# A change to a kernel

A Trainium2 kernel in Tile. Each change is traced through the code before it is run; then its result is given, and at the end why.

## The inputs

From the reference program:

~~~python
D_MODEL = 1024
BATCH = 1
SEQ = 256
DEPTH = 2
GRID_W = 64
CTX_LEN = 256
HEAD_DIM = 64
ROPE_THETA = 10000.0
A_HEADS = 6
A_KV_HEADS = 2
B_CH = 256
CONV_W = 31
C_HEADS = 6
C_KV_HEADS = 2
WINDOW = 128
BLOCK = 128
A_Q = A_HEADS * HEAD_DIM
A_KV = A_KV_HEADS * HEAD_DIM
C_Q = C_HEADS * HEAD_DIM
C_KV = C_KV_HEADS * HEAD_DIM
D_MIX = A_Q + B_CH + C_Q
D_IN = A_Q + 2 * A_KV + 2 * B_CH + C_Q + 2 * C_KV
N_GROUPS = 4
EXPERTS_PER_GROUP = 8
N_EXPERTS = N_GROUPS * EXPERTS_PER_GROUP
TOP_K = 2
D_EXPERT = 512
MOE_CHUNK = 256
N_MOD = 6
EPS = 1e-6
ATTN_SCALE = HEAD_DIM ** -0.5
kernel_name = "hymba_diffusion_hybrid_hmoe"
_drawn_inputs = setup_inputs
def setup_inputs(seed: int = 0) -> dict:
    key = jax.random.key(seed)
    ks = jax.random.split(key, 32)
    f32 = jnp.float32
    def nrm(k, shape, scale):
        return jax.random.normal(k, shape, f32) * scale
    D = D_MODEL
    return {
        "x": nrm(ks[0], (BATCH, SEQ, D), 1.0),
        "c": nrm(ks[1], (BATCH, D), 1.0),
        "ctx": nrm(ks[2], (BATCH, CTX_LEN, D), 1.0),
        "c_ctx": nrm(ks[3], (D,), 1.0),
        "norm1_g": 1.0 + nrm(ks[4], (DEPTH, D), 0.05),
        "norm2_g": 1.0 + nrm(ks[5], (DEPTH, D), 0.05),
        "w_mod": nrm(ks[6], (DEPTH, D, N_MOD * D), 0.5 * D ** -0.5),
        "b_mod": nrm(ks[7], (DEPTH, N_MOD * D), 0.02),
        "w_in": nrm(ks[8], (DEPTH, D, D_IN), D ** -0.5),
        "q_norm_g": 1.0 + nrm(ks[9], (DEPTH, HEAD_DIM), 0.05),
        "k_norm_g": 1.0 + nrm(ks[10], (DEPTH, HEAD_DIM), 0.05),
        "conv_w": nrm(ks[11], (DEPTH, CONV_W, 1, B_CH), CONV_W ** -0.5),
        "conv_b": nrm(ks[12], (DEPTH, B_CH), 0.02),
        "conv_ln_g": 1.0 + nrm(ks[13], (DEPTH, B_CH), 0.05),
        "conv_ln_b": nrm(ks[14], (DEPTH, B_CH), 0.02),
        "sink": nrm(ks[15], (DEPTH, C_HEADS), 0.5),
        "w_out": nrm(ks[16], (DEPTH, D_MIX, D), D_MIX ** -0.5),
        "w_group": nrm(ks[17], (DEPTH, D, N_GROUPS), D ** -0.5),
        "b_group": nrm(ks[18], (DEPTH, N_GROUPS), 0.01),
        "w_expert": nrm(ks[19], (DEPTH, D, N_EXPERTS), D ** -0.5),
        "b_expert": nrm(ks[20], (DEPTH, N_EXPERTS), 0.01),
        "w_gate": nrm(ks[21], (DEPTH, N_EXPERTS, D, D_EXPERT), D ** -0.5),
        "w_up": nrm(ks[22], (DEPTH, N_EXPERTS, D, D_EXPERT), D ** -0.5),
        "w_down": nrm(ks[23], (DEPTH, N_EXPERTS, D_EXPERT, D), D_EXPERT ** -0.5),
        "final_g": 1.0 + nrm(ks[24], (D,), 0.05),
    }
def setup_inputs(seed=0):
    import zlib
    import numpy as np
    out = dict(_drawn_inputs(seed))
    spreads = {}
    factors = {'norm1_g': 4.501,
     'q_norm_g': 8.0,
     'k_norm_g': 8.0,
     'conv_b': 7.155,
     'conv_ln_g': 4.529,
     'conv_ln_b': 8.0,
     'sink': 8.0,
     'b_group': 5.672,
     'b_expert': 5.447}
    for name, (base, spread) in spreads.items():
        noise = np.random.default_rng([zlib.crc32(name.encode()), seed]).standard_normal(out[name].shape)
        drawn = base * np.exp(spread * noise) if base else spread * noise
        out[name] = __import__('jax').numpy.asarray(drawn.astype(out[name].dtype))
    for name, factor in factors.items():
        out[name] = (out[name] * factor).astype(out[name].dtype)
    return out
~~~

## The kernel

This version passes the check below. Parts that the changes do not touch are left out, as marked.

~~~python
from contextlib import ExitStack
import numpy as np
import concourse.bass as bass
import concourse.tile as tile
from concourse import mybir
from concourse.bass import ds
from concourse._compat import with_exitstack
F32 = mybir.dt.float32
F32R = mybir.dt.float32r
BF = mybir.dt.bfloat16
I32 = mybir.dt.int32
AF = mybir.ActivationFunctionType
OP = mybir.AluOpType
# ... lines 14 to 16 left out
D = 1024
KC = D // 128
SEQ = 256
DEPTH = 2
# ... lines 21 to 30 left out
def trunk(ctx: ExitStack, tc: tile.TileContext, t_in, rope, out, cfg):
    nc = tc.nc
    pe, ve, sc, gp, sp = nc.tensor, nc.vector, nc.scalar, nc.gpsimd, nc.sync
    (x_d, c_d, ctx_d, cctx_d, n1_d, n2_d, wmod_d, bmod_d, win_d, qg_d, kg_d, cw_d, cb_d, lg_d, lb_d,
     sink_d, wout_d, wgrp_d, bgrp_d, wexp_d, bexp_d, wgate_d, wup_d, wdown_d, fg_d) = t_in
    ring = ctx.enter_context(tc.tile_pool(name="ring", bufs=1))
    per = ctx.enter_context(tc.tile_pool(name="per", bufs=1))
    sm = ctx.enter_context(tc.tile_pool(name="sm", bufs=2))
    rt = ctx.enter_context(tc.tile_pool(name="rt", bufs=1))
# ... lines 40 to 42 left out
    ps1 = ctx.enter_context(tc.tile_pool(name="ps1", bufs=4, space=PSUM))
    ctx.enter_context(tc.manual_schedule(engines={ET.SP}))
    def K4(name, shape=(128, 1024), dt=F32):
        return k4.tile(list(shape), dt, tag="k4", name=name)
# ... lines 47 to 55 left out
    def P2(name, dt=F32):
        return ps2.tile([128, 2, 512], dt, tag="p2", name=name)
    def P1(name, dt=F32):
        return ps1.tile([128, 512], dt, tag="p1", name=name)
    turn = [0]
    def slot(name):
        turn[0] += 1
        return ring.tile([128, 2048], F32, tag=f"ring{turn[0] % cfg['ring']}", name=name)
# ... lines 64 to 98 left out
    gp.iota(jp, pattern=[[1, 128]], base=0, channel_multiplier=-1)
    ident = per.tile([128, 128], F32, name="ident")
    ve.tensor_scalar(ident, jp, 0.0, None, op0=OP.is_equal)
    identr = per.tile([128, 128], F32R, name="identr")
    ve.tensor_copy(identr, ident)
    identb = per.tile([128, 128], BF, name="identb")
    ve.tensor_copy(identb, ident)
    tri = per.tile([128, 128], BF, name="tri")
    ve.tensor_scalar(tri, jp, 0.0, None, op0=OP.is_gt)
# ... lines 108 to 113 left out
    masks = per.tile([128, 2, 128], BF, name="masks")
# ... lines 115 to 117 left out
    gp.iota(i64i, pattern=[[1, 64]], base=1, channel_multiplier=0)
# ... lines 119 to 136 left out
    gp.iota(i16i, pattern=[[1, 16]], base=0, channel_multiplier=0)
# ... lines 138 to 157 left out
    for r, src in ((0, cb_d), (4, lg_d), (8, lb_d)):
# ... lines 159 to 164 left out
        gp.dma_start(t, bass.AP(tensor=src.tensor, offset=src.offset, ap=[[0, 128], [1, n]]))
# ... lines 166 to 177 left out
        sc.activation(sm.tile([128, 1], F32, name="warm"), after[:, 0:1], AF.Sqrt, scale=0.0)
# ... lines 179 to 190 left out
    xT = per.tile([128, KC, 512], F32, name="xT")
    ssq0 = per.tile([128, 4], F32, name="ssq0")
    for i in range(4):
        scr = K4("sqs")
        sc.activation(scr, xtok[i], AF.Square, accum_out=ssq0[:, i:i + 1])
# ... lines 196 to 198 left out
        dst = xT[:, :, 128 * i:128 * i + 128]
        src = pt.rearrange("p a (b f) -> p (a b) f", f=128)
# ... lines 201 to 216 left out
    def mod_load(l, m, c0, nc, load=load_k):
        f = 128 * nc
        nr = (1024 if load is load_k4 else 2048) // f * 128
        ws = [load(wmod_d[l][nr * a:nr * a + nr, 1024 * m + 128 * c0:1024 * m + 128 * c0 + f], "wm") for a in range(D // nr)]
# ... lines 221 to 273 left out
        ve.tensor_tensor(u, r, r, op=OP.mult)
        ve.scalar_tensor_tensor(u, u, -0.5, v, op0=OP.mult, op1=OP.mult)
        ve.scalar_tensor_tensor(r, u, 1.5, r, op0=OP.add, op1=OP.mult)
# ... lines 277 to 280 left out
    def modulate(l, r):
# ... lines 282 to 285 left out
        hs, ls = [], []
# ... lines 287 to 308 left out
    def split_w(w, n, name, tag="w", eng=None):
        h = K2(name + "h", (128, n), F32R, tag)
        sc.copy(h, w)
        lo = K2(name + "l", (128, n), F32R, tag)
        (eng or cfg_eng("wl")).tensor_tensor(lo, w, h.bitcast(F32), op=OP.subtract)
        return h, lo
# ... lines 315 to 354 left out
        ve.tensor_tensor(dst, t1, t2, op=OP.add)
# ... lines 356 to 367 left out
    def layer(l):
        last = l == DEPTH - 1
        NT = 2 if last else 4
# ... lines 371 to 380 left out
        h_mul, h_scale, h_shift, hH, hL = modulate(l, r1)
# ... lines 382 to 384 left out
        def load_kv(j):
            if j % 2 == 0:
                wkv.append(slot("wkv").rearrange("p (k f) -> p k f", f=512))
            rows = w[256 * j:256 * j + 256]
# ... lines 389 to 429 left out
        if l > 0:
            h_mul(0)
            h_scale(0)
            ws = Splits(wKV, 512)
# ... lines 434 to 445 left out
        def product_kv(k, wh, wl, tiles=range(4)):
# ... lines 447 to 451 left out
        order = ExitStack()
# ... lines 453 to 484 left out
        else:
            for k in range(KC):
# ... lines 487 to 490 left out
                product_kv(k, *ws.next())
        order.close()
# ... lines 493 to 496 left out
        V = K4("V", (128, 4, 256))
        kns = []
        for i in range(4):
            kv = pk[i].rearrange("p (g a f) -> p g a f", g=2, a=2)
            kn = K2("kn", (128, 4, 64))
            sc.copy(kn.rearrange("p (g h) d -> p g (h d)", g=2), kv[:, :, 0])
            sc.copy(V[:, i].rearrange("p (g f) -> p g f", g=2), kv[:, :, 1])
            kns.append(kn)
        todo_steps = []
        ca = K4("ca", (128, 2, 512))
        def tap(m, t):
            a = ca[:, m, :N].rearrange("p (s t) -> p s t", t=SEQ)
            g = gpad[:, m, :NS, t:t + SEQ]
            wt = cw[:, l, t, m:m + 1]
            if t == 0:
                ve.tensor_scalar(a, g, wt, vb[:, 2 * l + m:2 * l + m + 1], op0=OP.mult, op1=OP.add)
            else:
                ve.scalar_tensor_tensor(a, g, wt, a, op0=OP.mult, op1=OP.add)
# ... lines 515 to 519 left out
        def between(k):
            n = phase[0]
            with tc.manual_schedule(engines={ET.DVE}):
                for _ in range(cfg["st"][l][n][k]):
# ... lines 524 to 528 left out
        def project_q(g):
            if g == 0:
                t2 = [P2("pq") for _ in range(NS)]
                pq = [t2[i // 2][:, i % 2, 0:384] for i in range(NT)]
            else:
                pq = [P1("pq")[:, 0:384] for i in range(NT)]
            wQ = load_1024(w[:, 1152 * g:1152 * g + 384], "wq")
            ws = Splits(wQ, 384)
            for k in range(KC):
                wh, wl = ws.next()
                for i in range(NT):
                    for n, (ww, hh) in enumerate(passes(k, wh, wl)):
                        pe.matmul(pq[i], hh(k, 128 * i, 128), ww, start=k == 0 and n == 0, stop=k == KC - 1 and n == 2)
                between(k)
            return pq
        kH = [K4("kH", (128, 2, 512), F32R) for _ in range(2)]
        kL = [K4("kL", (128, 2, 512), F32R) for _ in range(2)]
        def key_rstd():
            r = head_rstd([kn[:, 0:2] for kn in kns], 2, "rk")
            for i in range(4):
                kn = kns[i]
                ve.tensor_tensor(kn[:, 0:2], kn[:, 0:2], r[:, i, :, None].to_broadcast([128, 2, 64]), op=OP.mult)
                gp.tensor_tensor(kn[:, 0:2], kn[:, 0:2], gqk[:, l, 1, None, :].to_broadcast([128, 2, 64]), op=OP.mult)
        def key_tile(i, two=False):
# ... lines 553 to 558 left out
            sc.copy(tH, kb)
            ve.tensor_tensor(tL, kb, tH.bitcast(F32), op=OP.subtract)
            pt2 = P2("pkt", F32R) if two else None
            for n, (src, dst) in enumerate(((tH, kH), (tL, kL))):
                pt = pt2[:, n] if two else P1("pkt", F32R)
                for h in range(4):
                    pe.transpose(pt[:, 128 * h:128 * h + 128], src[:, h].rearrange("p a d -> p (a d)"), identr)
                for g in range(2):
                    sc.copy(dst[g][:, :, 128 * i:128 * i + 128],
                            pt[:, 256 * g:256 * g + 256].bitcast(F32).rearrange("p (h t) -> p h t", h=2))
        pqs, q0 = [], []
        dsts = [[K4("qT", (128, 2, 512), F32R) for _ in range(3)] for _ in range(2)]
        qT = [lambda h, c0, n=128, dst=dst: dst[h // 2][:, h % 2, c0:c0 + n] for dst in dsts]
        def query_rstd():
            r = head_rstd(q0, 6, f"rq{NT}")
            for i in range(NT):
                ve.tensor_tensor(q0[i], q0[i], r[:, i, :, None].to_broadcast([128, 6, 64]), op=OP.mult)
                gp.tensor_tensor(q0[i], q0[i], gqk[:, l, 0, None, :].to_broadcast([128, 6, 64]), op=OP.mult)
        def query_tile(g, i, two=False):
# ... lines 578 to 582 left out
            pt2 = P2("pqt", F32R).rearrange("p a b -> p (a b)") if two else None
            for a, nh in ((0, 4), (4, 2)):
                t = K2("tq", (128, nh, 2, 64), F32R)
                v = src[:, a:a + nh]
                sc.copy(t[:, :, 0], v)
                ve.tensor_tensor(t[:, :, 1], v, t[:, :, 0].bitcast(F32), op=OP.subtract)
                pt = pt2[:, 128 * a:128 * a + 128 * nh] if two else P1("pqt", F32R)
                for h in range(nh):
                    pe.transpose(pt[:, 128 * h:128 * h + 128], t[:, h].rearrange("p a d -> p (a d)"), identr)
                for h in range(0, nh, 2):
                    sc.copy(dsts[g][(a + h) // 2][:, :, 128 * i:128 * i + 128],
                            pt[:, 128 * h:128 * h + 256].bitcast(F32).rearrange("p (h t) -> p h t", h=2))
        def gated_unit():
            if l == 0:
                pu = P2("pu")
                parts = [split_u(k, 1) for k in range(2)]
                for k in range(KC):
                    if k + 2 < KC:
# ... lines 601 to 605 left out
            ws = Splits(load_1024(w[:, 640:1152], "wU"), 512)
            pu = P2("pu")
            pu = [pu[:, o // 2, N * (o % 2):N * (o % 2) + N] for o in range(4)]
            for k in range(KC):
                wh, wl = ws.next()
                for o in range(4):
                    for n, (ww, hh) in enumerate(passes(k, wh, wl)):
                        pe.matmul(pu[o], ww[:, 128 * o:128 * o + 128], hh(k, 0, N), start=k == 0 and n == 0 and o % 2 == 0,
                                  stop=k == KC - 1 and n == 2 and o % 2 == 1)
# ... lines 615 to 617 left out
        def first_queries():
            pqs.append(project_q(0))
            for i in range(NT):
                qn = K2("qn", (128, 6, 64))
                sc.copy(qn, heads_of(pqs[0][i]))
                q0.append(qn)
            todo_steps.extend([query_rstd] + [lambda i=i: query_tile(0, i, phase[0] == 2) for i in range(NT)])
        todo_steps += [key_rstd] + [lambda i=i: key_tile(i, phase[0] == 2) for i in range(4)]
        for f in (gated_unit, first_queries) if cfg["u1"][l] else (first_queries, gated_unit):
# ... lines 627 to 632 left out
        def conv_norm():
            p = P1("cm")
# ... lines 635 to 637 left out
            for m in range(2):
                ve.tensor_tensor(ca[:, m, :N], ca[:, m, :N], p[:, :N], op=OP.subtract)
# ... lines 640 to 645 left out
            pr = P1("cr")
            row_bcast(pr, r, NT)
            for m in range(2):
# ... lines 649 to 652 left out
                sc.copy(cH[:, m, :N], y[:, :N])
                ve.tensor_tensor(cL[:, m, :N], y[:, :N], cH[:, m, :N].bitcast(F32), op=OP.subtract)
            sqrt_table(y)
        cH = K4("cH", (128, 2, 512), F32R)
        cL = K4("cL", (128, 2, 512), F32R)
        def unit(g, j, i):
            nb = 1 if i < 2 else 2
            S = P2("S")
            for b in range(nb):
                for h in range(2):
                    q = qT[g](3 * h + j, 128 * (i + b))
                    masked = g == 1 and i < 2
                    o, ks = (S[:, h, :], slice(0, 512)) if i < 2 else (S[:, h, 256 * b:256 * b + 256], slice(256, 512))
                    pe.matmul(o, q, kH[g][:, h, ks], start=True, stop=False)
                    pe.matmul(o, q, kL[g][:, h, ks], start=False, stop=not masked)
                    if masked:
                        pe.matmul(S[:, h, 128 - 128 * i:256 - 128 * i], identb, masks[:, i], start=False, stop=True)
# ... lines 670 to 679 left out
            P = K4("P", (128, 2, 512))
# ... lines 681 to 687 left out
            if g == 1:
                es = sm.tile([128, 4], F32, name="es")[:, :n]
                ve.tensor_tensor(es.rearrange("p (h b) -> p h b", b=nb), nm.rearrange("p (h b) -> p h b", b=nb), ns,
                                 op=OP.subtract)
# ... lines 692 to 695 left out
            PT = K4("PT", (128, 2, 512))
            for h in range(2):
                pt = P1("pT")
                for kt in range(4):
                    pe.transpose(pt[:, 128 * kt:128 * kt + 128], P[:, h, 128 * kt:128 * kt + 128], ident)
                (sc.copy if h else ve.tensor_copy)(PT[:, h], pt)
            po = P1("po")
# ... lines 703 to 709 left out
            for b in range(nb):
                for h in range(2):
                    pe.matmul(po[64 * h:64 * h + 64, 256 + 128 * b:384 + 128 * b],
                              rl[:, h * nb + b:h * nb + b + 1].to_broadcast([128, 64]), ident, start=True, stop=True)
            nq = 128 * nb
            rs = K2("ars", (128, nq), tag="a")
            sc.copy(rs, po[:, 256:256 + nq])
            ve.tensor_tensor(rs, po[:, 0:nq], rs, op=OP.mult)
            mh = qT[g](j, 128 * i, nq)
            sc.copy(mh, rs)
            ve.tensor_tensor(qT[g](3 + j, 128 * i, nq), rs, mh.bitcast(F32), op=OP.subtract)
        conv(len(taps))
        n = 0
        for g in range(2):
            for j in range(3):
                for i in range(2 if last else 3):
# ... lines 726 to 738 left out
        def chunked(a):
            return a.rearrange("t (a p k) -> t a k p", a=2, k=4)
        def bcast_row(m, s, name, of=lambda a: a):
            t = K4(name)
            p = P2(name)
            for k in range(KC):
                pe.transpose(p[:, k // 4, (k % 4) * 128:(k % 4) * 128 + 128],
                             mod[l][:, m, k, s:s + 1].to_broadcast([128, 128]), ident)
            t_ = t if of is not chunked else t.rearrange("t (a k p) -> t a k p", a=2, k=4)
            sc.copy(t_, of(p.rearrange("p a b -> p (a b)")))
            return t
        def router_bias():
            p = P1("pcb")
            for k in range(KC):
                pe.matmul(p[0:2, :64], mod[l][:, 3, k, :], wr[:, k, :], start=k == 0, stop=k == KC - 1)
            c2 = sm.tile([2, 64], F32, name="c2")
            sc.copy(c2, p[0:2, :64])
            cb = rt.tile([128, 2, 36], F32, name="cb")
            for s in range(NS):
                pe.matmul(p[:, 128 * s + 128:128 * s + 192], ident[0:2, s:s + 1].to_broadcast([2, 128]), c2, start=True, stop=True)
            ve.tensor_tensor(cb[:, :NS], p[:, 128:128 + 128 * NS].rearrange("p (s e) -> p s e", s=NS)[:, :, 0:36],
                             rb[:, l, None, :].to_broadcast([128, NS, 36]), op=OP.add)
            return cb
        uT = []
# ... lines 763 to 779 stand in the diff
            for n, (ww, mm) in enumerate(((w[0], mh), (w[0], ml), (w[1], mh))):
                pe.matmul(po, ww[:, 128 * o4:128 * o4 + 128], mm, start=c == order[0] and n == 0, stop=c == order[-1] and n == 2)
        NB = NT // 2
        nn = 128 * NB
        U = lambda k, c0, n: uT[k // 2][:, k % 2, c0:c0 + n]
        sq_ = {}
        def residual(o, po):
            for s in range(NS):
                sl = slice(256 * s, 256 * s + 256)
                ve.scalar_tensor_tensor(xT[:, o, sl], po[:, sl], mod[l][:, 2, o, s:s + 1], xT[:, o, sl], op0=OP.mult, op1=OP.add)
            q = sq_[o] = square(o, N)
            if 0 < o < KC - 2:
                gp.tensor_tensor(sq_[0][:, :N], sq_[0][:, :N], q[:, :N], op=OP.add)
            if o % 2 == 0:
                uT.append(K4("uT", (128, 2, 512)))
            for s in range(NS):
                sl = slice(256 * s, 256 * s + 256)
                sc.activation(uT[-1][:, o % 2, sl], xT[:, o, sl], AF.Identity, scale=amod[l][:, 1, o, s:s + 1])
        def logits(k):
# ... lines 799 to 805 stand in the diff
            return (wgate_d, wup_d)[m][l, 2 * pr + e][512 * a:512 * a + 512].rearrange("(p k) f -> p k f", k=4)
        def down(a, e, pr):
            return wdown_d[l, 2 * pr + e][256 * a:256 * a + 256].rearrange("(p k) d -> p k d", k=2)
        def down_half(h, e, pr):
            return [wdown_d[l, 2 * pr + e][256 * a:256 * a + 256, 512 * h:512 * h + 512].rearrange("(p k) d -> p k d", k=2)
# ... lines 811 to 814 left out
        def preload():
            key = keys.pop(0)
            pre[key] = load_rows(weights_of(*key), "wp")
        def preload_k4():
            key = keys.pop(0)
            src = weights_of(*key)
            n = src.shape[1] // 2
            t = []
            for b in range(2):
                v = K4("wp", (128, n, src.shape[2]))
                sp.dma_start(v, src[:, n * b:n * b + n])
                t.append(v)
            pre[key] = t
        if cfg["xs"]:
            key = keys.pop(cfg["xk"])
            src = weights_of(*key)
            xs = extra.enter_context(tc.tile_pool(name=f"xs{l}", bufs=1)).tile([128, *src.shape[1:]], F32, name="xs")
            sp.dma_start(xs, src)
            pre[key] = xs
        late_mod = mod_load(*todo.pop(0), 0, 8) if todo else None
        for _ in range(cfg["ring"]):
# ... lines 836 to 857 stand in the diff
        wrA = []
        for s in range(NS):
            t = K2("wrA", (128, KC, 64))
            gp.tensor_tensor(t, wr, amod[l][:, 1, :, s, None].to_broadcast([128, KC, 64]), op=OP.mult)
            wrA.append(t)
        Brow = []
        for c in order[cfg["wo1"]:4]:
# ... lines 865 to 868 left out
        Brow.append(bcast_row(3, 0, "Brow", chunked))
        pl = P2("pl")[:, 0]
        for o in range(4):
            if o == 3:
                ps = P1("ps")
                sum_tokens(ps, sq_[0], NT, True, False)
            for i in range(4):
                product(po_[o][:, :N], o, order[4 + i], late[order[4 + i]])
            if o == 0 and NS > 1:
                Brow.append(bcast_row(3, 1, "Brow", chunked))
# ... lines 879 to 885 left out
        sum_tokens(ps, sq_[6], NT, False, False)
        logits(6)
        sum_tokens(ps, sq_[7], NT, False, True)
        logits(7)
        r2 = rstd(ps[:, :NT], NT, D, f"n2{NT}")
        ls = K2("ls")[:, :nn]
        sc.copy(ls, pl[:, :nn])
# ... lines 893 to 915 stand in the diff
        lv = plt[:, :128 * NB].rearrange("p (b h e) -> p h b e", b=NB, h=2)[:, :, :, 0:36]
        for t in range(NT):
            ve.scalar_tensor_tensor(lg[:, t], lv[:, t // NB, t % NB], r2[:, t:t + 1], cb[:, t // 2], op0=OP.mult, op1=OP.add)
        tmp = [K2("rt", (128, 4, 4, 32)) for _ in range(2)]
# ... lines 920 to 923 left out
        def T1(name):
            return rt.tile([128, 4], F32, name=name)[:, :NT]
        bc = lambda a, n: a[:, :, None].to_broadcast([128, NT, n])
        row = lambda a, n: a[:, None, :].to_broadcast([128, NT, n])
        glog, elog = lg[:, :, 0:4], lg[:, :, 4:36]
        gmx = T1("gmx")
        ve.tensor_reduce(gmx, glog, axis=AX.X, op=OP.max)
        xo = []
# ... lines 932 to 942 stand in the diff
            ve.scalar_tensor_tensor(q, q, 64.0, row(ids, n), op0=OP.mult, op1=OP.add)
            ix = T1(name)
            ve.tensor_reduce(ix, q, axis=AX.X, op=OP.min)
            return ix
        gix = first_max(glog, gmx, eid[:, :4], 4, "gix")
        em = T("em", 32)
        ve.tensor_tensor(em, row(gid, 32), bc(gix, 32), op=OP.not_equal)
        el = T("el", 32)
        ve.scalar_tensor_tensor(el, em, NEG, elog, op0=OP.mult, op1=OP.add)
        m1 = T1("m1")
        ve.tensor_reduce(m1, el, axis=AX.X, op=OP.max)
        i1 = first_max(el, m1, eid, 32, "i1")
# ... lines 955 to 965 stand in the diff
            for i in range(cfg["prex"]):
                key = keys.pop(0)
                src = weights_of(*key)
                v = xT[:, 4 * i:4 * i + 4].rearrange("p k f -> p (k f)").rearrange("p (k f) -> p k f", f=src.shape[2])
                sp.dma_start(v, src)
                pre[key] = v
# ... lines 972 to 974 left out
        ve.tensor_reduce(m2, el2, axis=AX.X, op=OP.max)
        i2 = first_max(el2, m2, eid, 32, "i2")
        s2 = T("s2", 32)
        ve.tensor_tensor(s2, row(eid, 32), bc(i2, 32), op=OP.is_equal)
        sel = T("sel", 32)
        ve.tensor_tensor(sel, s1, s2, op=OP.add)
# ... lines 981 to 1000 stand in the diff
            sc.activation(ge, ge, AF.Exp)
            e2 = T1("e2")
            ve.tensor_tensor(e2, m2, m1, op=OP.subtract)
            sc.activation(e2, e2, AF.Exp)
            gval = T1("gval")
            ve.tensor_reduce(gval, ge, axis=AX.X, op=OP.add)
            ve.reciprocal(gval, gval)
            w1 = T1("w1")
            ve.tensor_scalar(w1, e2, 1.0, None, op0=OP.add)
            ve.reciprocal(w1, w1)
            ve.tensor_tensor(w1, w1, gval, op=OP.mult)
            w2 = T1("w2")
            ve.tensor_tensor(w2, w1, e2, op=OP.mult)
            wt = rt.tile([128, 4, 32], F32, name="wt")[:, :NT]
            ve.tensor_tensor(wt, s1, bc(w1, 32), op=OP.mult)
            ve.tensor_tensor(s2, s2, bc(w2, 32), op=OP.mult)
            ve.tensor_tensor(wt, wt, s2, op=OP.add)
            whl = rt.tile([128, 4, 32, 2], F32R, name="whl")[:, :NT]
            ve.tensor_copy(whl[:, :, :, 0], wt)
            ve.tensor_tensor(whl[:, :, :, 1], wt, whl[:, :, :, 0].bitcast(F32), op=OP.subtract)
            cnt = rt.tile([32, 1], F32, name="cnt")
            ve.tensor_copy(cnt, pp[:32, 128:129])
            ppt = P1("ppt")
            for t in range(NT):
                pe.transpose(ppt[:32, 128 * t:128 * t + 128], pos[:, t, :], ident)
            posT = K2("posT", (32, 512), F32R)
            sc.copy(posT[:, :N], ppt[:32, :N])
            return wt, whl, cnt, posT
        def row_adders(YH, YL, oht, new=P1):
            def d_major(o):
                pc = new("pc")
                pe.matmul(pc, YH[:, 128 * o:128 * o + 128], oht, start=True, stop=False)
                pe.matmul(pc, YL[:, 128 * o:128 * o + 128], oht, start=False, stop=True)
                for s in range(2):
                    sl = slice(256 * s, 256 * s + 256)
                    ve.scalar_tensor_tensor(xT[:, o, sl], pc[:, sl], mod[l][:, 5, o, s:s + 1], xT[:, o, sl],
                                            op0=OP.mult, op1=OP.add)
            def t_major(t, hf):
                pc = new("pc")
                o_, sl = oht[:, 128 * t:128 * t + 128], slice(512 * hf, 512 * hf + 512)
                pe.matmul(pc, o_, YH[:, sl], start=True, stop=False)
                pe.matmul(pc, o_, YL[:, sl], start=False, stop=True)
                ve.tensor_tensor(xo[t][:, sl], xo[t][:, sl], pc, op=OP.add)
            if last:
                return [lambda t=t, hf=hf: t_major(t, hf) for hf in range(2) for t in range(2)]
            return [lambda o=o: d_major(o) for o in range(KC)]
        def y_tiles():
            return K4("YH", (128, 1024), F32R), K4("YL", (128, 1024), F32R), K4("Yg") if last else None
        def split_y(py, h, rows, tiles):
            YH, YL, y = tiles
            sl = slice(512 * h, 512 * h + 512)
            py = py[:rows]
            if last:
                ve.tensor_tensor(y[:rows, sl], py, g2r[:rows, sl], op=OP.mult)
                py = y[:rows, sl]
            sc.copy(YH[:rows, sl], py)
            ve.tensor_tensor(YL[:rows, sl], py, YH[:rows, sl].bitcast(F32), op=OP.subtract)
        def quad(qd):
            OH = K4("OH", (128, 4, 4, 64), F32R)
            xg = [K4("xg", (128, KC, 128)) for e in range(2)]
            ws = sm.tile([128, 2], F32, name="ws")
            cur = {}
            def onehot():
                n = NT // 2 if qd == 0 else NT
                for t in range(0, NT, n):
                    ve.tensor_tensor(OH[:, t:t + n], pos[:, t:t + n, 4 * qd:4 * qd + 4, None].to_broadcast([128, n, 4, 64]),
                                     i64[:, None, None, :].to_broadcast([128, n, 4, 64]), op=OP.is_equal)
            def gather(k):
                if k % 2 == 0:
                    cur["p"] = P1("pg")
                p = cur["p"]
                dst = p[:, 256 * (k % 2):256 * (k % 2) + 256]
                for t in range(NT):
                    rhs = OH[:, t].rearrange("p e s -> p (e s)")
                    pe.matmul(dst, hH[t][:, 128 * k:128 * k + 128], rhs, start=t == 0, stop=False)
                    pe.matmul(dst, hL[t][:, 128 * k:128 * k + 128], rhs, start=False, stop=t == NT - 1)
                if k % 2:
# ... lines 1078 to 1083 stand in the diff
                    for t in range(NT):
                        pe.matmul(pw[:, 4 * e:4 * e + 4], OH[:, t, 2 * e:2 * e + 2].rearrange("p e s -> p (e s)"),
                                  whl[:, t, 4 * qd + 2 * e:4 * qd + 2 * e + 2].rearrange("p e s -> p (e s)"),
                                  start=t == 0, stop=t == NT - 1)
                w8 = sm.tile([128, 2, 2, 2], F32, name="w8")
                for e in range(2):
# ... lines 1090 to 1096 stand in the diff
                return lambda k: t[:, k]
            n = 1 if m == 2 else 2
            return lambda k: t[k // n][:, k % n]
        def pair(pr, xg, ws, burst, final, finish):
            p = P2("pgu")
            for m in range(2):
                for a in range(2):
                    w_ = (load_rows_two([weights_of(pr, m, a, e) for e in range(2)], "we") if final else
                          [weight(m, a, e, pr) for e in range(2)])
                    for k in range(4 * a, 4 * a + 4):
                        for e in range(2):
                            pe.matmul(p[64 * e:64 * e + 64, m, :], xg[:, k, 64 * e:64 * e + 64], w_[e](k % 4),
                                      start=k == 0, stop=k == KC - 1)
# ... lines 1110 to 1116 left out
            ve.scalar_tensor_tensor(act, p[:, 1], ws, sil, op0=OP.mult, op1=OP.mult)
            burst(1)
            pt = P1("pat")
            for f in range(4):
                pe.transpose(pt[:, 128 * f:128 * f + 128], act.rearrange("s (a p k) -> s a k p", a=2, k=2)[:, f // 2, f % 2], ident)
            actT = K2("actT", tag="w")
            sc.copy(actT, pt)
# ... lines 1124 to 1126 left out
            def slots():
                pb = P1("pb")
                se = sm.tile([32, 2, 64], F32R, name="se")
                gp.tensor_copy(se, ident[:32, 2 * pr:2 * pr + 2, None].to_broadcast([32, 2, 64]))
                pe.matmul(pb[:, :N], se.rearrange("p a b -> p (a b)"), posT[:, :N], start=True, stop=True)
# ... lines 1132 to 1138 left out
            if final:
                for h in range(2):
                    py = P2("py")[:, 0]
# ... lines 1142 to 1148 left out
                    if h == 0 or not last:
# ... lines 1150 to 1152 left out
            py = P2("py")
# ... lines 1154 to 1165 left out
        def overflow_count():
            nbl = rt.tile([32, 1], F32, name="nbl")
            full = rt.tile([32, 8], F32, name="full")
            ve.tensor_tensor(full, cnt.to_broadcast([32, 8]), thr, op=OP.is_gt)
            ve.tensor_reduce(nbl, full, axis=AX.X, op=OP.add)
            return nbl
        def overflow(nbl):
            pe_ = P1("pends")
            pe.matmul(pe_[:, :32], nbl.to_broadcast([32, 128]), upto, start=True, stop=True)
            ends = rt.tile([128, 32], F32, name="ends")
# ... lines 1176 to 1179 left out
            tab = rt.tile([128, 17], F32, name="tab")
# ... lines 1181 to 1183 left out
            off = rt.tile([128, 16], F32, name="off")
            ve.tensor_reduce(off, before, axis=AX.X, op=OP.max)
            ve.tensor_tensor(off, i16, off, op=OP.subtract)
            ve.tensor_scalar(off, off, 1.0, float(CAP), op0=OP.add, op1=OP.mult)
            tabi = rt.tile([128, 17], I32, name="tabi")
            ve.tensor_scalar(tabi, tab, 31.0, None, op0=OP.min)
            return tabi, off
        def overflow_blocks(tabi, off):
            nblk = nc.values_load(tabi[0:1, 16:17], min_val=0, max_val=16)
            sb = {n: K2(n, s, d, "w" if s == (128, 512) else "t") for n, s, d in (
                ("bOH", (128, 4, 64), F32R), ("boht", (64, 512), F32R), ("bx", (128, KC, 64), F32),
                ("bsil", (128, 512), F32), ("bact", (128, 512), F32), ("bactT", (128, 512), F32))}
            sb["y"] = y_tiles()
            sb["w"] = [K4("bw", (128, 2, 512)) for _ in range(2)]
            sb["p"] = [P1("bp") for _ in range(2)]
            sb["p2"] = P2("bp2")
# ... lines 1200 to 1203 left out
        def block(i, e, off, sb):
            pc = rt.tile([128, 4], F32, name="bpos")[:, :NT]
            ve.tensor_copy(pc[:, :, None], pos[:, :, ds(e, 1)])
            oc = rt.tile([128, 1], F32, name="boff")
            ve.tensor_copy(oc, off[:, ds(i, 1)])
            ve.tensor_scalar(pc, pc, oc, None, op0=OP.subtract)
            wc = rt.tile([128, 4], F32, name="bw")[:, :NT]
            ve.tensor_copy(wc[:, :, None], wt[:, :, ds(e, 1)])
# ... lines 1212 to 1216 left out
            for h in range(2):
                p = sb["p"][h]
                for t in range(NT):
                    pe.matmul(p[:64], OHx[:, t], hH[t][:, 512 * h:512 * h + 512], start=t == 0, stop=False)
                    pe.matmul(p[:64], OHx[:, t], hL[t][:, 512 * h:512 * h + 512], start=False, stop=t == NT - 1)
                ve.tensor_copy(rows_[:64, 512 * h:512 * h + 512], p[:64])
            p = sb["p"][0]
            for k in range(KC):
                pe.transpose(p[:, 64 * k:64 * k + 64], rows_[:64, 128 * k:128 * k + 128], ident[:64, :64])
            xg = sb["bx"]
            ve.tensor_copy(xg.rearrange("p k s -> p (k s)"), p)
            p = sb["p"][1]
            for t in range(NT):
                pe.transpose(p[:64, 128 * t:128 * t + 128], OHf[:, t], ident)
            oht = sb["boht"]
            sc.copy(oht[:, :N], p[:64, :N])
# ... lines 1233 to 1235 left out
            ws = rt.tile([64, 1], F32, name="bws")
            ve.tensor_copy(ws, p[:64, 0:1])
            p = sb["p2"]
            for m, src in enumerate((wgate_d, wup_d)):
                for k2_ in range(4):
                    w_ = sb["w"][k2_ % 2]
                    rows = src[l, ds(e, 1), 512 * (k2_ // 2):512 * (k2_ // 2) + 512, :].rearrange("o (p k) f -> p (o k) f", k=4)
                    gp.dma_start(w_, rows[:, 2 * (k2_ % 2):2 * (k2_ % 2) + 2])
                    for b in range(2):
                        k = 2 * k2_ + b
                        pe.matmul(p[:64, m, :], xg[:, k, :], w_[:, b, :], start=k == 0, stop=k == KC - 1)
            sil, act, actT = sb["bsil"], sb["bact"], sb["bactT"]
            sc.activation(sil[:64], p[:64, 0], AF.Silu)
            ve.scalar_tensor_tensor(act[:64], p[:64, 1], ws, sil[:64], op0=OP.mult, op1=OP.mult)
            pt = sb["p"][1]
            for f in range(4):
                pe.transpose(pt[:, 64 * f:64 * f + 64], act[:64, 128 * f:128 * f + 128], ident[:64, :64])
            sc.copy(actT[:, :256], pt[:, :256])
            for f in range(4):
                w_ = sb["w"][f % 2]
                gp.dma_start(w_, wdown_d[l, ds(e, 1), 128 * f:128 * f + 128, :].rearrange("o p (h d) -> p (o h) d", h=2))
# ... lines 1257 to 1259 left out
                split_y(p[:, h], h, 64, sb["y"])
            YH, YL = sb["y"][:2]
            turn = [0]
            def new(name):
                turn[0] ^= 1
# ... lines 1265 to 1275 stand in the diff
            YH, YL, Yg = tiles
            if not last:
                adders = row_adders(YH, YL, oht)
                for o in range(4 * h, 4 * h + 4):
                    adders[o]()
                    q = sq_[o] = square(o, N)
                    if o in (1, 2, 3):
                        gp.tensor_tensor(sq_[0], sq_[0], q, op=OP.add)
                if h == 1:
                    p = P1("ss1")
                    for i, o in enumerate((0, 4, 5, 6, 7)):
# ... lines 1287 to 1289 left out
            if h == 0:
                adders = row_adders(YH, YL, oht)
                for t in range(2):
                    adders[t]()
                    sc.activation(scr[t][:, 0:512], xo[t][:, 0:512], AF.Square, accum_out=ssf[:, t, 0:1])
                    gp.tensor_tensor(xo[t][:, 0:512], xo[t][:, 0:512], fg[:, 0:512], op=OP.mult)
                return
            for q in range(2):
                sl = slice(512 + 256 * q, 768 + 256 * q)
                ve.tensor_tensor(Yg[:, sl], py[:, 256 * q:256 * q + 256], g2r[:, sl], op=OP.mult)
            for q in range(2):
                sl = slice(512 + 256 * q, 768 + 256 * q)
                for t in range(2):
                    pc = P1("pc")
                    pe.matmul(pc[:, :256], oht[:, 128 * t:128 * t + 128].bitcast(F32), Yg[:, sl], start=True, stop=True)
                    ve.tensor_tensor(xo[t][:, sl], xo[t][:, sl], pc[:, :256], op=OP.add)
                    sc.activation(scr[t][:, sl], xo[t][:, sl], AF.Square, accum_out=ssf[:, t, q + 1:q + 2])
# ... lines 1307 to 1309 left out
            for t in range(2):
                sl = slice(512, 1024)
                ve.scalar_tensor_tensor(scr[t][:, sl], xo[t][:, sl], r[:, t:t + 1], fg[:, sl], op0=OP.mult, op1=OP.mult)
                sc.activation(scr[t][:, 0:512], xo[t][:, 0:512], AF.Identity, scale=r[:, t:t + 1])
                for sl in (slice(0, 512), slice(512, 1024)):
                    sp.dma_start(out[0, 128 * t:128 * t + 128, sl], scr[t][:, sl])
# ... lines 1316 to 1325 stand in the diff
                    n = 6 if qd else 0
                    mine, steps = (steps[:n], steps[n:]) if e == 0 else (steps, [])
                    hot = 1 if len(mine) > 4 else 0
                    at = [adders[:3] + mine[:hot] if qd or e else [weights], mine[hot:6], adders[3:5], adders[5:]]
                    at[3] += mine[6:]
                    if not mine:
                        at[1], at[2] = at[2], []
                    if qd == 0 and e == 0:
                        at[0].append(lambda: table.append(overflow_count()))
                        at[1].append(lambda: table.append(overflow(table.pop())))
                    def burst(i):
                        for f in at[i]:
                            f()
                    final = qd == 7 and e == 1
                    if final and last:
                        fg = K4("fg")
                        bcast_load(fg, fg_d, D)
                        scr = [K4("fs") for _ in range(2)]
                        ssf = sm.tile([128, 2, 3], F32, name="ssf")
                    adders = pair(2 * qd + e, cur[0][e], cur[1][:, e:e + 1], burst, final, finish)
            cur = nxt
            if qd == 1:
                extra.close()
            if qd == 5:
                overflow_blocks(*table[0])
# ... lines 1351 to 1355 left out
_CFG = {"g0": 6, "hv": (3,), "fpri": 1000, "kw": ((12, 6), (6, 4)), "prex": 2, "ff": (3, 2), "n0": 0, "wo1": 2,
        "pre": (3, 4), "ring": 8, "k4": 18, "k2": {"w": 6, "t": 7, "m": 1, "a": 2}, "tls": 1, "ha": (), "xs": 1,
# ... lines 1358 to 1369 left out
def build(shapes, cfg=None):
# ... lines 1371 to 1375 left out
    with tile.TileContext(nc, schedule_with_timeline_sim=bool((cfg or _CFG).get("tls"))) as tc:
        trunk(tc, t_in, rope, out, cfg or _CFG)
# ... lines 1378 to 1385 left out
~~~

## The check

Each version is built for the chip and then run in the instruction-level simulator with its race detector on. The run must end, and the outputs must be finite and agree with the reference within bounds. A version can fail by a data race, a semaphore race, a deadlock, NaN or inf, wrong values, a read of memory that it has not written, or a refusal by the build. The simulator fills memory that was never written with NaN and refuses most reads of bytes that still belong to an earlier tile. Tile gives a tile its slot at its first write; tiles of one tag take their slots in the order in which the code first writes them, while other ready work may be reordered; a deadlock over slots is found when the kernel is built. The race detector takes semaphore waits and drains, with what follows from them, as order. Queue order serves between TensorE's matmuls and transposes, except in the row-tile case below; on another engine it does not order a compute instruction's write after an earlier compute instruction's read, whatever the distance. It also counts as data races, when nothing orders them, two engines on one PSUM bank and 32-partition quadrant, reads included; two matmuls from different row tiles of one tiling mode into one bank and quadrant; and two Pool instructions in which different Q7 cores both read or both write the same 16 partitions, the cores being counted from each operand's start partition. A wait on an engine's compute instruction covers its earlier compute instructions. Most reads of SBUF or PSUM bytes last written under another tensor's name are refused, padding included.

## Change 1, to the kernel above

~~~diff
--- before.py
+++ after.py
@@ -763,17 +763,17 @@
         finish_mods(l, 4)
         if last:
             finish_mods(l, 5)
-        def load_wo(oh):
-            t = [slot("wo").rearrange("p (c f) -> p c f", f=512) for _ in range(2)]
-            cols = slice(512 * oh, 512 * oh + 512)
+        def load_wo():
             src = wout_d[l]
-            for h in range(2):
-                hp = slice(64 * h, 64 * h + 64)
-                sp.dma_start(t[0][hp, 0:3, :], src[192 * h:192 * h + 192, cols].rearrange("(j d) f -> d j f", d=64))
-                sp.dma_start(t[1][hp, 1:4, :], src[640 + 192 * h:832 + 192 * h, cols].rearrange("(j d) f -> d j f", d=64))
-            sp.dma_start(t[0][:, 3, :], src[384:512, cols])
-            sp.dma_start(t[1][:, 0, :], src[512:640, cols])
-            return lambda c: t[c // 4][:, c % 4, :]
+            t = [slot("wo").rearrange("p (c f) -> p c f", f=1024) for _ in range(4)]
+            for n, part in enumerate((((0, 0, 2),), ((0, 128, 1), (1, 640, 1)), ((0, 704, 2),))):
+                for h in range(2):
+                    for i, r, m in part:
+                        r += 192 * h
+                        sp.dma_start(t[n][64 * h:64 * h + 64, i:i + m, :], src[r:r + 64 * m].rearrange("(j d) f -> d j f", d=64))
+            sp.dma_start(t[3], src[384:640].rearrange("(c p) f -> p c f", p=128))
+            at = {c: (i // 2, i % 2) for i, c in enumerate(order)}
+            return lambda oh, c: t[at[c][0]][:, at[c][1], 512 * oh:512 * oh + 512]
         order = (0, 1, 2, 5, 6, 7, 3, 4)
         def product(po, o4, c, w):
             mh, ml = mixed(c)
@@ -799,7 +799,7 @@
             for hf in range(2):
                 pe.matmul(pl[64 * hf:64 * hf + 64, :nn], wrA[hf % NS][:, k, :], xT[:, k, nn * hf:nn * hf + nn],
                           start=k == 0, stop=k == KC - 1)
-        wo = [load_wo(0), load_wo(1)]
+        wo = load_wo()
         pp2 = [P2("pwo"), P2("pwo")]
         pre = {}
         def gate_up(m, a, e, pr):
@@ -836,22 +836,22 @@
             preload()
         def first_half(cs):
             for c in cs:
-                w = split_w(wo[0](c), 512, "w")
+                w = split_w(wo(0, c), 512, "w")
                 for o in range(4):
                     product(pp2[o // 2][:, o % 2, :N], o, c, w)
         first_half(order[:6])
         cb = router_bias()
         po_ = [P1("pwo") for _ in range(4)]
         for i in range(cfg["wo1"]):
-            w = split_w(wo[1](order[i]), 512, "w")
+            w = split_w(wo(1, order[i]), 512, "w")
             for o in range(4):
                 product(po_[o][:, :N], o, order[i], w)
         first_half(order[6:])
         late = {}
         for c in order[cfg["wo1"]:]:
             t = K4("wo2", (128, 2, 512), F32R)
-            sc.copy(t[:, 0], wo[1](c))
-            ve.tensor_tensor(t[:, 1], wo[1](c), t[:, 0].bitcast(F32), op=OP.subtract)
+            sc.copy(t[:, 0], wo(1, c))
+            ve.tensor_tensor(t[:, 1], wo(1, c), t[:, 0].bitcast(F32), op=OP.subtract)
             late[c] = (t[:, 0], t[:, 1])
         rorder = ExitStack()
         rorder.enter_context(tc.manual_schedule(engines={ET.PE, ET.DVE, ET.Activation, ET.Pool}))
@@ -893,23 +893,28 @@
         plt = P1("plt")
         hH = [K4("hH", (128, 1024), F32R) for _ in range(NT)]
         hL = [K4("hL", (128, 1024), F32R) for _ in range(NT)]
+        ht, hf = {}, {}
+        def turned(t, ks=range(KC)):
+            if t not in ht:
+                ht[t] = P2("ht")
+            for k in ks:
+                pe.transpose(ht[t][:, k // 4, (k % 4) * 128:(k % 4) * 128 + 128], U(k, 128 * t, 128), ident)
         def tokens(t):
-            p = P2("ht")
-            for k in range(KC):
-                pe.transpose(p[:, k // 4, (k % 4) * 128:(k % 4) * 128 + 128], U(k, 128 * t, 128), ident)
-            h = K4("h")
-            p = p.rearrange("p a b -> p (a b)")
+            p = ht[t].rearrange("p a b -> p (a b)")
             rows = lambda a: a.rearrange("t (a k p) -> t a k p", a=2, k=4)
             for a in range(2):
-                ve.scalar_tensor_tensor(rows(h)[:, a], chunked(p)[:, a], r2[:, t:t + 1], rows(Brow[t // 2])[:, a],
+                ve.scalar_tensor_tensor(rows(hf[t])[:, a], chunked(p)[:, a], r2[:, t:t + 1], rows(Brow[t // 2])[:, a],
                                         op0=OP.mult, op1=OP.add)
-            sc.copy(hH[t], h)
-            (ve if t in cfg["hv"] else gp).tensor_tensor(hL[t], h, hH[t].bitcast(F32), op=OP.subtract)
+            sc.copy(hH[t], hf[t])
+        def low(t):
+            ve.tensor_tensor(hL[t], hf[t], hH[t].bitcast(F32), op=OP.subtract)
+        turned(0, range(4))
+        for b in range(NB):
+            pe.transpose(plt[:, 128 * b:128 * b + 128], ls[:, 128 * b:128 * b + 128], ident)
+        turned(0, range(4, KC))
+        turned(1)
         for t in range(NT // 2):
-            tokens(t)
-            if t == 0:
-                for b in range(NB):
-                    pe.transpose(plt[:, 128 * b:128 * b + 128], ls[:, 128 * b:128 * b + 128], ident)
+            hf[t] = K4("h")
         for _ in range(2):
             preload_k4()
         lg = rt.tile([128, 4, 36], F32, name="lg")[:, :NT]
@@ -932,11 +937,11 @@
         def own_rows():
             for t in range(2):
                 xo.append(K4("xo"))
-                p = P2("xot")
-                for k in range(KC):
-                    pe.transpose(p[:, k // 4, (k % 4) * 128:(k % 4) * 128 + 128], xT[:, k, 128 * t:128 * t + 128], ident)
-                sc.copy(xo[t], p.rearrange("p a b -> p (a b)"))
-            return bcast_row(5, 0, "g2r")
+                for a in range(2):
+                    p = P1("xot")
+                    for k in range(4):
+                        pe.transpose(p[:, 128 * k:128 * k + 128], xT[:, 4 * a + k, 128 * t:128 * t + 128], ident)
+                    sc.copy(xo[t][:, 512 * a:512 * a + 512], p)
         def first_max(v, mx, ids, n, name):
             q = T("fm", n)
             ve.tensor_tensor(q, v, bc(mx, n), op=OP.is_lt)
@@ -955,11 +960,11 @@
         s1 = T("s1", 32)
         ve.tensor_tensor(s1, row(eid, 32), bc(i1, 32), op=OP.is_equal)
         for t in range(NT // 2, NT):
-            tokens(t)
+            hf[t] = K4("h")
         if late_mod:
             late_mod()
         if last:
-            g2r = own_rows()
+            own_rows()
         for _ in range(cfg["pre"][l] - 2):
             preload_k4()
         if last:
@@ -981,20 +986,18 @@
         selb = rt.tile([128, 4, 32], BF, name="selb")[:, :NT]
         ve.tensor_copy(selb, sel)
         def keep_warm(n):
-            if n:
-                p = P1("warm")
-                for _ in range(n):
-                    pe.matmul(p, identr, hH[0][:, 0:512], start=True, stop=True)
-        keep_warm(cfg["kw"][l][0])
+            p = P1("warm")
+            for _ in range(n):
+                pe.matmul(p[:, 0:256], identb, masks.rearrange("p a b -> p (a b)"), start=True, stop=True)
         pp = P1("pp")
         for t in range(NT):
             for u in range(t + 1):
                 pe.matmul(pp[:, 32 * t:32 * t + 32], tri if u == t else onesb, selb[:, u, :], start=u == 0, stop=u == t)
         for u in range(NT):
             pe.matmul(pp[:32, 128:130], selb[:, u, :], onesb[:, 0:2], start=u == 0, stop=u == NT - 1)
+        tokens(0)
         pos = rt.tile([128, 4, 32], F32, name="pos")[:, :NT]
         ve.scalar_tensor_tensor(pos, pp[:, :32 * NT].rearrange("p (t e) -> p t e", e=32), 1.0, sel, op0=OP.add, op1=OP.mult)
-        keep_warm(cfg["kw"][l][1])
         def expert_weights():
             ge = T("ge", 4)
             ve.tensor_tensor(ge, glog, bc(gmx, 4), op=OP.subtract)
@@ -1078,6 +1081,18 @@
                     v = p.rearrange("p (b e s) -> p b e s", b=2, e=2)
                     for e in range(2):
                         sc.copy(xg[e][:, k - 1:k + 1, :], v[:, :, e])
+            def gather_all(t):
+                if t == 0:
+                    cur["all"] = [P1("pg") for _ in range(KC // 2)]
+                rhs = OH[:, t].rearrange("p e s -> p (e s)")
+                for k in range(KC):
+                    dst = cur["all"][k // 2][:, 256 * (k % 2):256 * (k % 2) + 256]
+                    pe.matmul(dst, hH[t][:, 128 * k:128 * k + 128], rhs, start=t == 0 and k % 2 == 0, stop=False)
+                    pe.matmul(dst, hL[t][:, 128 * k:128 * k + 128], rhs, start=False, stop=t == NT - 1 and k % 2 == 1)
+                    if t == NT - 1 and k % 2:
+                        v = cur["all"][k // 2].rearrange("p (b e s) -> p b e s", b=2, e=2)
+                        for e in range(2):
+                            sc.copy(xg[e][:, k - 1:k + 1, :], v[:, :, e])
             def weights():
                 pw = P1("pw")
                 for e in range(2):
@@ -1090,7 +1105,7 @@
                     ve.tensor_tensor(w8[:, e], pw[:, 4 * e:4 * e + 4].rearrange("p (a b) -> p a b", b=2),
                                      half[:, :, None].to_broadcast([128, 2, 2]), op=OP.mult)
                 ve.tensor_reduce(ws, w8.rearrange("p e a b -> p e (a b)"), axis=AX.X, op=OP.add)
-            return (xg, ws), [onehot, weights] + [lambda k=k: gather(k) for k in range(KC)]
+            return (xg, ws), [onehot, weights] + [lambda k=k: gather(k) for k in range(KC)], gather_all
         def weight(m, a, e, pr):
             t = pre.pop((pr, m, a, e), None) or load_rows(weights_of(pr, m, a, e), "we")
             if not isinstance(t, list):
@@ -1265,11 +1280,19 @@
                 return sb["p"][turn[0]]
             for f in row_adders(YH[:64], YL[:64], oht[:, :N], new):
                 f()
-        (cur, steps), table = quad(0), []
-        onehot, weights = steps[:2]
-        gathers = steps[2:]
-        for f in [onehot] + gathers:
-            f()
+        (cur, (onehot, weights, *_), gather_all), table = quad(0), []
+        onehot()
+        if last:
+            g2r = bcast_row(5, 0, "g2r")
+        for t in range(1, NT):
+            if t > 1:
+                turned(t)
+            tokens(t)
+            low(t - 1)
+            keep_warm(8)
+        low(NT - 1)
+        for t in range(NT):
+            gather_all(t)
         wt, whl, cnt, posT = expert_weights()
         rorder.close()
         def finish(h, tiles, oht, py):
@@ -1316,10 +1339,10 @@
         man = lambda: tc.manual_schedule(engines={ET.PE, ET.DVE, ET.Activation})
         adders = []
         for qd in range(8):
-            nxt, steps = quad(qd + 1) if qd < 7 and (qd or cfg["n0"]) else (None, [])
+            nxt, steps, _ = quad(qd + 1) if qd < 7 and (qd or cfg["n0"]) else (None, [], None)
             for e in range(2):
                 if qd == 0 and e == 1 and not cfg["n0"]:
-                    nxt, steps = quad(1)
+                    nxt, steps, _ = quad(1)
                 if not last and qd == 7 and e == 1:
                     trans.enter_context(tc.manual_schedule(engines={ET.PE, ET.DVE, ET.Activation, ET.Pool}))
                 with man():
~~~

### Trace

1. Hunks in diff order.
 - `load_wo` builds four ring tiles `[128, 2, 1024]` in place of two calls of two tiles `[128, 4, 512]`; column choice moves to the returned lambda.
 - `wo = load_wo()` and the uses `wo(0, c)`, `wo(1, c)`.
 - Token hunk: new `ht`, `hf`, `turned`, `tokens`, `low`; tags `p2` and `k4`; the `plt` transposes move between halves of `turned(0)`.
 - `own_rows`: four `P1` tiles replace two `P2` tiles; `g2r` moves out.
 - `tokens(t)` for later `t` becomes only `hf[t] = K4("h")`.
 - `keep_warm` uses `identb` and `masks`; `tokens(0)` is placed between the `pp` matmuls and `pos`.
 - `gather_all` adds four `P1` tiles held over all `t`.
 - `quad` returns three values; the quad 0 call site is a new loop; later callers unpack three.

2. Output weights, by number. `order = (0, 1, 2, 5, 6, 7, 3, 4)`, so `at` gives 0:(0,0), 1:(0,1), 2:(1,0), 5:(1,1), 6:(2,0), 7:(2,1), 3:(3,0), 4:(3,1). Old chunk c < 3 held rows `192h + 64c` on half h; the new `(0, 0, 2)` gives rows 192h to 192h+127 for c = 0, 1, and `(0, 128, 1)` gives c = 2. Old chunks 5 to 7 began at 640+192h; new `(1, 640, 1)` is c = 5 and `(0, 704, 2)` is c = 6, 7. Rows 384:640 fill c = 3 and 4. Every half of every chunk is written. `order` is assigned after the `def` but before the call. Four slots of 2048 fp32 are taken, the same count as before. This hunk is right.

3. Token tiles: does each one exist before its read? `turned(0, range(4))` creates `ht[0]`, the second call fills k = 4..7, `turned(1)` fills `ht[1]`. With DEPTH 2, layer 0 has NT = 4 and the loop calls `turned(2)` and `turned(3)` before their `tokens`. `hf[0..NT-1]` are all made by the two short loops. `low(t-1)` reads `hH[t-1]` and `hf[t-1]`, written by `tokens(t-1)`. Names and bytes agree.

4. PSUM pairs. PSUM has 8 banks, and `ps1` takes 4, so `ps2` cannot have more than two two-bank slots; its line is left out. `ht[0]` and `ht[1]` fill both. `turned(2)` needs `ht[0]` free: `tokens(0)` is earlier in code and its readers need only `r2`, `Brow` and `ht[0]`. In the last layer `g2r` needs one as well, and `tokens(0)` is again earlier. `own_rows` comes before `tokens(0)`, which explains its move to `P1`. No cycle on `p2`.

5. `keep_warm(8)`: `identb` and `masks` are both BF, output 256 columns, each matmul with its own start. It writes a bank nobody reads. Legal, and its slot is freed once the matmuls end.

6. K4 pressure in layer 0 around `low(1)`: four `uT`, one `Brow`, the preloads, `OH`, `hH`, `hL` and `hf` come near 18. `uT` is freed by `turned(3)`, which needs only `ht[1]` free, that is `tokens(1)`. No dependence on `low(1)` appears, so no cycle from the printed lines; some K4 holders are in lines left out.

7. `gather_all` accumulation. At t = 0, k = 0 has `start` and clears the bank's bits over all four quadrants; k = 1 has `start=False` and finds its bits clear, so it overwrites. The Trainium skill's PSUM page gives this as a working idiom: first flag once per bank, disjoint columns after. At t = 1..NT-1 both halves add. `stop` is on k odd only at the last t, and the page says it has no effect. Values would be right.

8. `gather_all` slots. `ps1` is `bufs=4`, every tile with `tag="p1"`. At t = 0 the loop runs k = 0..7 and first writes `cur["all"][0]` at k = 0, `[1]` at k = 2, `[2]` at k = 4, `[3]` at k = 6. None is read until t = NT-1, so all four are live together, and every slot of the tag must be theirs. Which other `p1` tile is still live? `plt` is read into `lg` earlier; `warm` has no reader; `xot` tiles are copied earlier. `pp` is read by `pos`, but also by `ve.tensor_copy(cnt, pp[:32, 128:129])`, which stands in `expert_weights`. That function is called after `for t in range(NT): gather_all(t)`. So `pp` still holds one slot when k = 6 of t = 0 wants a fourth.

9. Can the `cnt` copy run before that matmul? `rorder.enter_context(tc.manual_schedule(engines={ET.PE, ET.DVE, ET.Activation, ET.Pool}))` is open here; `rorder.close()` follows `expert_weights()`. Taking that context to keep each named engine in code order:
 - PE: matmul k = 6, t = 0 into `all[3]` waits for `pp`'s slot. All later PE work, t = 1..NT-1 included, queues behind it.
 - ACT: `sc.copy(xg[e]...)` at t = NT-1 waits for those matmuls, and `sc.activation(ge, ge, AF.Exp)` stands behind the copies in code order.
 - DVE: in `expert_weights`, `ve.tensor_reduce(gval, ge, ...)` reads the result of that `Exp`, and the `cnt` copy comes after it, behind `w1`, `wt` and `whl`.
 So `cnt` waits for `gval`, `gval` for `Exp`, `Exp` for the `xg` copies, the copies for the matmuls, and the matmuls for `cnt` to release `pp`. The cycle closes.

10. Is there an escape? The release of `pp` depends on all its accessors, `cnt` among them. In the old code `gather(k)` made a `pg` per pair of k and evacuated it with `k % 2`, so one or two slots were enough while `pp` stayed live; that is the changed condition. In layer 0 (NT = 4) and in the last layer (NT = 2) the same five tiles are live against four slots. If the context only advised the order, `Exp` and then `cnt` could be picked earlier, as they need only `glog`, `gmx`, `m1`, `m2` and the like; the printed lines, with PE, DVE and Activation all listed, point the other way.

11. Remaining places. `quad` callers: `(cur, (onehot, weights, *_), gather_all), table` unpacks three and then the list; `nxt, steps, _` matches, and the `None` tuple has three. `weights` is still used at `[weights]`. `own_rows` writes all of `xo[t]` in two halves before `prex` reuses `xT`. `low` is on DVE for fp32 bits into F32R, as it was for `cfg["hv"]` tiles. No race appears in these.

12. Weighing: data placement, accumulation and names hold. The one fault is the five-live-tiles cycle on tag `p1`, met in layer 0 when slots are assigned, before any simulated value. The forecast is a slot deadlock found at build; the doubt is how strictly the manual schedule binds the order.

Verdict before the run: it deadlocks (chance of passing: 13 in 100).

### Result

The version deadlocked.

~~~text
DeadlockException: Deadlock detected!
Tile se_3990 (needed by I-3991, InstTensorCopy from kernel.py::1145) is waiting for a slot of tag 'se' (without tag= or offset=, a tile's tag is its name) of pool 'sm' (bufs=2); all of that tag's slots are held by se_3583, se_3758.
Tile we_3596 (needed by I-3597, InstDMACopy from kernel.py::77) is waiting for a slot of tag 'ring7' of pool 'ring' (bufs=1); all of that tag's slots are held by wp_2778.
Tile pg_3396 (needed by I-3409, InstMatmult from kernel.py::1090) is waiting for a slot of tag 'p1' of pool 'ps1' (bufs=4); all of that tag's slots are held by pg_3393, pg_3394, pg_3395, pp_3309.
If the tiles on a line above must be live at the same time, raise bufs= for their tag or give some of them another tag.
  line 1405, in kernel: nc = build({n: arrays[f"in_{n}_dram"].shape for n in _INS})
  line 1399, in build: with tile.TileContext(nc, schedule_with_timeline_sim=bool((cfg or _CFG).get("tls"))) as tc:
~~~

## Trying a fix

Steps 8 and 9 found this fault: pg_3396 is the fourth tile of `cur["all"]`, pg_3393 to pg_3395 are the first three, and pp_3309 is `pp`, awaiting the `cnt` copy. A repair must read `pp` fully before `gather_all`; moving that copy beside `pos` does so.

~~~diff
--- before.py
+++ after.py
@@ -999,4 +999,6 @@
         pos = rt.tile([128, 4, 32], F32, name="pos")[:, :NT]
         ve.scalar_tensor_tensor(pos, pp[:, :32 * NT].rearrange("p (t e) -> p t e", e=32), 1.0, sel, op0=OP.add, op1=OP.mult)
+        cnt = rt.tile([32, 1], F32, name="cnt")
+        ve.tensor_copy(cnt, pp[:32, 128:129])
         def expert_weights():
             ge = T("ge", 4)
@@ -1022,6 +1024,4 @@
             ve.tensor_copy(whl[:, :, :, 0], wt)
             ve.tensor_tensor(whl[:, :, :, 1], wt, whl[:, :, :, 0].bitcast(F32), op=OP.subtract)
-            cnt = rt.tile([32, 1], F32, name="cnt")
-            ve.tensor_copy(cnt, pp[:32, 128:129])
             ppt = P1("ppt")
             for t in range(NT):
~~~

Both readers of `pp` then precede `onehot` on DVE and need only matmuls already issued, so four `p1` slots become available to the four `pg` tiles. `cnt` stays in scope for `expert_weights` through the closure, with its bytes unchanged. The remaining risk is the last layer, which the first message never reached: the preloads, `xo`, `g2r`, `OH`, `xg`, `hH` and `hL` come to about 18 tiles of `k4`, equal to its count. That leaves a pass likely, not certain. Chance of passing: 82 in 100.

The patched version passed the check.

The pass confirms that `pp` held the missing slot, and that the slot and `k4` budgets suffice in both layers; the patched version was not run on a chip. The patch cures the fault. The text before the run was too strict in saying that a repair must read `pp` fully before `gather_all`. By step 9, the `cnt` copy need only stand ahead of the `gval` reduction in DVE's order, which waits for `Exp`; fewer `pg` tiles open at once would also break the cycle. Neither was run on this version. All of the change stays, with `gather_all` intact. What it gives up is small: the `cnt` copy now stands ahead of `onehot` in DVE's fixed order. No other place to mend shows. The other hunks passed together; none was tested alone.

## Why change 1 failed

The deciding rule is the code's `bufs=4` for tag `p1`: a slot is freed only after the last accessor of its tile, and under the open `rorder` context the `cnt` copy cannot pass the earlier DVE instructions, among them the `gval` reduction, which waits for the gathers through `Exp`. The message confirms it. In the passing kernel, `gather(k)` emptied each `pg` at odd k, so `pp` could stay live through the gathers.

On a chip. The build stops while the instructions are being ordered, so no program exists and nothing reaches a chip.

The trace in hindsight. The forecast was right. Step 8 decided it by counting four `pg` plus `pp` against four slots, and step 9 closed the cycle.

Step 10 is false in one point: it says `Exp` and then `cnt` "need only `glog`, `gmx`, `m1`, `m2` and the like", but `cnt` reads `pp`. The conclusion does not rest on it.

Step 9 took the manual schedule to keep code order; the result supports that. Step 6 left K4 room open because holders are left out; the patched version was built and passed with the same K4 tiles, so that room suffices.

To carry over. When a change keeps several PSUM tiles of one tag open until a later loop trip, count them against `bufs` with every older tile of that tag that has a reader waiting, by data or by a fixed engine order, for the work that those tiles hold up. A reader that merely stands after the loop in the code, and waits for none of that work, closes no cycle.
